# A change to a kernel

A Trainium2 kernel in raw Bass. Each change is traced through the code before it is run; then its result is given, and at the end why.

## The inputs

From the reference program:

~~~python
D_MODEL = 1024
BATCH = 1
SEQ = 1024
DEPTH = 2
DEC_BATCH = 8
DEC_SEQ = 8
PAST_LEN = 2048
PAGE_SIZE = 128
HEAD_DIM = 64
N_HEADS_A = 8
N_KV_A = 2
N_HEADS_B = 8
N_KV_B = 8
N_ATTN_HEADS = N_HEADS_A + N_HEADS_B
WINDOW_A = 128
DILATED_BRANCHES = ((128, 1), (512, 4), (2048, 16))
WINDOW_B = 2048
BLK = 128
POOL_WINDOWS = (2, 4, 8, 16)
N_POOL_GROUPS = 4
POOL_GROUP = D_MODEL // N_POOL_GROUPS
POOL_CTX = 15
D_FF = 4 * D_MODEL
N_ATTN_LAYERS = (DEPTH + 1) // 2
N_POOL_LAYERS = DEPTH // 2
RMS_EPS = 1e-6
NEG = -1e30
Q_A = N_HEADS_A * HEAD_DIM
Q_B = N_HEADS_B * HEAD_DIM
KV_A_W = N_KV_A * HEAD_DIM
KV_B_W = N_KV_B * HEAD_DIM
D_IN = Q_A + Q_B + 2 * KV_A_W + 2 * KV_B_W
D_MIX = Q_A + Q_B
kernel_name = "hybrid_swa_sink_dilated_pool_decoder_step"
_drawn_inputs = setup_inputs
def setup_inputs(seed: int = 0) -> dict:
    key = jax.random.key(seed)
    ks = jax.random.split(key, 16)
    nrm = jax.random.normal
    f32 = jnp.float32
    buf_a = min(WINDOW_A, PAST_LEN)
    buf_b = min(WINDOW_B, PAST_LEN)
    return {
        'x_prompt': nrm(ks[0], (BATCH, SEQ, D_MODEL), f32),
        'x_sample': nrm(ks[1], (DEC_BATCH, DEC_SEQ, D_MODEL), f32),
        'cache_a_k': nrm(ks[2], (N_ATTN_LAYERS, DEC_BATCH, buf_a, N_KV_A, HEAD_DIM), f32),
        'cache_a_v': nrm(ks[3], (N_ATTN_LAYERS, DEC_BATCH, buf_a, N_KV_A, HEAD_DIM), f32),
        'cache_b_k': nrm(ks[4], (N_ATTN_LAYERS, DEC_BATCH, buf_b, N_KV_B, HEAD_DIM), f32),
        'cache_b_v': nrm(ks[5], (N_ATTN_LAYERS, DEC_BATCH, buf_b, N_KV_B, HEAD_DIM), f32),
        'state_pool': nrm(ks[6], (N_POOL_LAYERS, DEC_BATCH, POOL_CTX, D_MODEL), f32),
        'norm_g': 1.0 + 0.05 * nrm(ks[7], (DEPTH, 4, D_MODEL), f32),
        'attn_w_in': nrm(ks[8], (N_ATTN_LAYERS, D_MODEL, D_IN), f32) * D_MODEL ** -0.5,
        'attn_w_out': nrm(ks[9], (N_ATTN_LAYERS, D_MIX, D_MODEL), f32) * D_MIX ** -0.5,
        'attn_sinks': 0.5 * nrm(ks[10], (N_ATTN_LAYERS, N_HEADS_A), f32),
        'pool_w': nrm(ks[11], (N_POOL_LAYERS, N_POOL_GROUPS, POOL_GROUP, POOL_GROUP), f32) * POOL_GROUP ** -0.5,
        'pool_scale': 1.0 + 0.1 * nrm(ks[12], (N_POOL_LAYERS, D_MODEL), f32),
        'mlp_w1': nrm(ks[13], (DEPTH, D_MODEL, D_FF), f32) * D_MODEL ** -0.5,
        'mlp_w2': nrm(ks[14], (DEPTH, D_FF, D_MODEL), f32) * D_FF ** -0.5,
    }
def setup_inputs(seed=0):
    import zlib
    import numpy as np
    out = dict(_drawn_inputs(seed))
    spreads = {}
    factors = {}
    for name, (base, spread) in spreads.items():
        noise = np.random.default_rng([zlib.crc32(name.encode()), seed]).standard_normal(out[name].shape)
        drawn = base * np.exp(spread * noise) if base else spread * noise
        out[name] = __import__('jax').numpy.asarray(drawn.astype(out[name].dtype))
    for name, factor in factors.items():
        out[name] = (out[name] * factor).astype(out[name].dtype)
    return out
~~~

## The kernel

This version passes the check below. Parts that the changes do not touch are left out, as marked.

~~~python
from contextlib import ExitStack
from dataclasses import dataclass, field
import numpy as np
import concourse.bass as bass
from concourse import mybir
F32 = mybir.dt.float32
F32R = mybir.dt.float32r
BF16 = mybir.dt.bfloat16
ALU = mybir.AluOpType
ACT = mybir.ActivationFunctionType
AX = mybir.AxisListType
P = 128
D = 1024
# ... lines 14 to 17 left out
NS = NB * NQ
TOK = SEQ + NS
PT = SEQ // P
NT = PT + 1
TOKEN_CHUNKS = ((0, 384), (384, 384), (768, 320))
HD = 64
# ... lines 24 to 34 left out
FAR = PAST - 512
FAR_TILES = FAR // 2 // P
NEAR_TILES = 512 // P
CT = FAR_TILES + NEAR_TILES
# ... lines 39 to 49 left out
def shape_constants():
# ... lines 51 to 54 left out
    rows = np.empty((CT, P), np.int64)
# ... lines 56 to 101 left out
class Core:
# ... lines 103 to 114 left out
    def at(self, name, offset, shape, dt=F32):
        return self.nc.alloc_sbuf_tensor_at(name, shape, dt, offset=offset)
    def sem(self, name):
        self.stage_sems.append(self.nc.alloc_semaphore(name=name))
        return self.stage_sems[-1]
# ... lines 120 to 127 left out
    def banks(self, first, n, width=512):
        return self.ps[:, first:first + n, :].rearrange("p a b -> p (a b)")[:, 0:n * 512 if width == 512 else width]
    def feature_banks(self, first):
        return self.banks(first, 2).rearrange("p (k c) -> p k c", k=KT)
# ... lines 132 to 151 left out
def root(core, pool, ms, rstd, shifted, ready, t):
    nc = core.nc
    col = slice(t, t + 1)
    nc.gpsimd.tensor_scalar(ms[:, col], ms[:, col], EPS, None, ALU.add).then_inc(shifted, 1)
    pool.wait_ge(shifted, t + 1)
    nc.gpsimd.tensor_tensor(rstd[:, col], ms[:, col], core.minus_half[:], ALU.pow).then_inc(ready, 1)
class PreNorm:
    def __init__(self, core, tag, gain, junk):
        self.gain, self.junk = gain, junk
        self.ms, self.rstd = core.stat(), core.stat()
        self.gain_in = core.sem(tag + "gain_in")
        self.squared = core.sem(tag + "squared")
        self.ms_shifted = core.sem(tag + "ms_shifted")
        self.rstd_ready = core.sem(tag + "rstd_ready")
        self.normed = core.sem(tag + "normed")
    def square(self, nc, act, x, t):
        if t >= 1:
            act.wait_ge(self.squared, t)
        nc.scalar.activation(self.junk, x, ACT.Square, scale=1.0 / 32,
                             accum_out=self.ms[:, t:t + 1]).then_inc(self.squared, 1)
    def root(self, core, pool, t):
        pool.wait_ge(self.squared, t + 1)
        root(core, pool, self.ms, self.rstd, self.ms_shifted, self.rstd_ready, t)
    def scale(self, nc, dve, x, out, t):
        if t == 0:
            dve.wait_ge(self.gain_in, 16)
        dve.wait_ge(self.rstd_ready, t + 1)
        nc.vector.scalar_tensor_tensor(out, x, self.rstd[:, t:t + 1], self.gain, ALU.mult, ALU.mult).then_inc(self.normed, 1)
class Turned:
# ... lines 181 to 188 left out
    def turn(self, core, pe, pre, t):
        pe.wait_ge(pre.normed, t + 1)
        n = len(self.ps)
        if t >= n:
            pe.wait_ge(self.lo_done, t - n + 1)
        for k in range(KT):
            last = core.nc.tensor.transpose(self.ps[t % n][:, k, :], self.xn[:, t % 2, k * P:(k + 1) * P],
                                            core.identity[:])
        last.then_inc(self.turned, 1)
    def take_hi(self, nc, act, t):
        act.wait_ge(self.turned, t + 1)
        c, new = new_columns(t)
        nc.scalar.activation(self.xT_hi[:, :, c], self.ps[t % len(self.ps)][:, :, new], ACT.Copy).then_inc(self.hi_done, 1)
    def take_lo(self, nc, dve, t):
        dve.wait_ge(self.hi_done, t + 1)
        c, new = new_columns(t)
        nc.vector.tensor_tensor(self.xT_lo[:, :, c], self.ps[t % len(self.ps)][:, :, new],
                                self.xT_hi[:, :, c].bitcast(F32), ALU.subtract).then_inc(self.lo_done, 1)
def in_project(core, x_src, gain, w_in, xT_hi, xT_lo, qT, kaT, kbT, v, outs):
# ... lines 208 to 212 left out
    with ExitStack() as mem:
# ... lines 214 to 235 left out
        def k_store(n, t):
            rows = slice(0, P) if t < PT else slice(P - NS, P)
# ... lines 238 to 250 left out
        with nc.Block() as block:
            @block.sync
            def _(sp):
                def load_x(t):
                    if t >= xs:
                        sp.wait_ge(pre.normed, t - xs + 1)
                    for rows, src in token_rows(*x_src, t):
                        sp.dma_start(x[rows, t % xs, :], src).then_inc(x_in[t % xs], 16)
                load_x(0)
                sp.dma_start(pre.gain, gain.partition_broadcast(P)).then_inc(pre.gain_in, 16)
# ... lines 261 to 285 left out
            def _(act):
# ... lines 287 to 293 left out
                def square(t):
                    act.wait_ge(x_in[t % xs], 16 * (t // xs + 1 + (t == PT)))
                    pre.square(nc, act, x[:, t % xs, :], t)
                def store_keys(i):
                    if (piece := k_store(*divmod(i, NT))) is not None:
                        dst, rows, cols = piece
                        act.wait_ge(kv_taken, i + 1)
                        act.dma_start(dst, k_rows[rows, i % ks, cols]).then_inc(k_stored[i % ks], 16)
# ... lines 302 to 391 left out
            def _(pe):
                def turn(i):
                    n = i // NT
                    pe.wait_ge(kv_taken, i + 1)
                    if i >= 2:
                        pe.wait_ge(kT_taken, i - 1)
                    for j in range(1 if n == 0 else 2):
                        last = nc.tensor.transpose(core.ps[:, i % 2, j * P:(j + 1) * P],
                                                   k_rows[:, i % ks, j * P:(j + 1) * P], core.identity[:])
                    last.then_inc(k_turned, 1)
# ... lines 402 to 449 left out
def cache_pair(cache, b, x):
    if x < FAR_TILES // 2:
        return cache[b].rearrange("(t m s e) c -> t m s (e c)", m=32, s=8, e=2)[x, :, 0:4, :]
    first = FAR + (x - FAR_TILES // 2) * 2 * P
    return cache[b, first:first + 2 * P, :].rearrange("(p e) c -> p (e c)", e=2)
def prompt_attention(core, qT, kaT, kbT, v, prompt_bias, sinks, keys):
# ... lines 456 to 460 left out
    with ExitStack() as mem:
# ... lines 462 to 565 left out
        with nc.Block() as block:
            @block.sync
            def _(sp):
                sp.dma_start(bias[:, 0:NH * WA], prompt_bias[:, 0:NH * WA]).then_inc(tables_in[0], 16)
                sp.dma_start(sink_b[:], sinks.partition_broadcast(P)).then_inc(tables_in[0], 16)
# ... lines 571 to 622 left out
            def _(dve):
                def take_outputs(u):
# ... lines 625 to 630 left out
                    nc.vector.tensor_tensor(qT[:, 4 * group:4 * group + 4, i * P:(i + 1) * P],
                                            core.ps[:, 6 + group, :].rearrange("p (j c) -> p j c", j=4),
                                            spread[:, x % 2, :].rearrange("p (j c) -> p j c", j=4), ALU.mult).then_inc(o_taken, 1)
                dve.wait_ge(tables_in[0], 32)
                nc.vector.tensor_scalar(neg_sink[:], sink_b[:], -1.0, None, ALU.mult).then_inc(sink_ready, 1)
                dve.wait_ge(sink_ready, 1)
                for step in range(STEPS + 1):
                    if step < U:
# ... lines 639 to 653 left out
                        nc.vector.tensor_tensor_reduce(probs[:, u % SB, 0:w], score_ps(u), table, -0.125, start,
                                                       ALU.add, ALU.min, least[:, i, d:d + 1]).then_inc(biased, 1)
# ... lines 656 to 673 left out
            def _(pe):
                def scores(u):
# ... lines 676 to 682 left out
                    for q, k in ((q_hi, k_hi), (q_hi, k_lo), (q_lo, k_hi)):
                        for c, kc, w in score_chunks(u):
                            for half in range(2):
                                rows = slice(half * HD, (half + 1) * HD)
# ... lines 687 to 691 left out
                def turn(n):
                    u, g, k = groups[n]
                    if n >= 2:
                        wait_for_copy(n - 2)
                    if is_spread(n):
                        i, j, _ = parts_of(u)
                        pe.wait_ge(rden_ready, u // NH + 1)
                        for p in range(4):
                            for half in range(2):
                                d = 2 * (j - 3 + p) + half
                                last = nc.tensor.matmul(core.ps[half * HD:(half + 1) * HD, 4 + n % 2, p * P:(p + 1) * P],
                                                        rden[:, i, d:d + 1].to_broadcast([P, HD]), core.identity[:],
                                                        start=True, stop=True)
                        last.then_inc(turned, 1)
                        return
                    if g == 0:
                        pe.wait_ge(exped, u + 2)
                    for half in range(2):
                        for t in range(k):
                            c = (half * k + t) * P
                            last = nc.tensor.transpose(core.ps[:, 4 + n % 2, c:c + P],
                                                       probs[:, (u + half) % SB, (g + t) * P:(g + t + 1) * P],
                                                       core.identity[:])
                    last.then_inc(turned, 1)
# ... lines 716 to 757 left out
def sample_attention(core, mem, qT, kaT, kbT, v, cache, sinks, bias_b, bias_a, keys):
# ... lines 759 to 808 left out
    PG = [(0, 4), (4, 4), (8, 3), (None, 2)]
# ... lines 810 to 815 left out
    at = {x: n for n, x in enumerate(order)}
# ... lines 817 to 822 left out
    def copy_entry(copy, n):
# ... lines 824 to 828 left out
        first, count = PG[x]
# ... lines 830 to 845 left out
    def sync(sp):
# ... lines 847 to 864 left out
        for h in range(NH):
            sp.dma_start(sink[h * NQ:(h + 1) * NQ, :],
                         sinks[h:h + 1].partition_broadcast(NQ)).then_inc(tables_in, 16)
# ... lines 868 to 902 left out
    def vector(dve):
# ... lines 904 to 909 left out
        def softmax(b):
# ... lines 911 to 917 left out
            nc.vector.tensor_tensor_reduce(pb[:, x, 0:W], score_b[:, 0:W], table_b[:, 0:W], 0.125, NEG,
                                           ALU.add, ALU.max, m_cache[:, b, 0:1]).then_inc(cache_biased, 1)
            nc.vector.tensor_tensor_reduce(pa[:, x, 0:P], score_a[:, 0:P], table_a[:, 0:P], 0.125, sink[:, 0:1],
                                           ALU.add, ALU.max, m_cache[0:HQ, b, 1:2]).then_inc(cache_biased, 1)
            dve.wait_ge(cache_biased, 2 * (b + 1))
            nc.vector.tensor_tensor_reduce(pb[:, x, own], score_b[:, W:W + NQ], table_b[:, W:W + NQ], 0.125,
                                           m_cache[:, b, 0:1], ALU.add, ALU.max, m[:, b, 0:1]).then_inc(biased, 1)
# ... lines 925 to 928 left out
            nc.vector.tensor_scalar(neg_m[:, b], m[:, b], -1.0, None, ALU.mult).then_inc(negated, 1)
        def normaliser(b):
            dve.wait_ge(exped, b + 1)
            nc.vector.tensor_tensor(den_sum[:, b], den[:, b, 0:2], den[:, b, 2:4], ALU.add).then_inc(den_ready, 1)
            dve.wait_ge(den_ready, 2 * b + 1)
            nc.vector.tensor_tensor(den_sum[0:HQ, b, 1:2], den_sum[0:HQ, b, 1:2], den[0:HQ, b, 4:5],
                                    ALU.add).then_inc(den_ready, 1)
            dve.wait_ge(den_ready, 2 * b + 2)
            nc.vector.reciprocal(rden[:, b], den_sum[:, b]).then_inc(rden_ready, 1)
        def o_copy(b):
# ... lines 939 to 943 left out
            nc.vector.tensor_scalar(o[0:HQ, P:2 * P], core.ps[0:HQ, 3, P:2 * P], rden[0:HQ, b, 1:2], None,
                                    ALU.mult).then_inc(o_copied, 1)
        def o_take(b):
            dve.wait_ge(o_turned, b + 1)
            for half in range(2):
                rows = slice(half * HD, (half + 1) * HD)
# ... lines 950 to 958 left out
        for half in range(2):
            rows = slice(half * HD, (half + 1) * HD)
# ... lines 961 to 985 left out
    def tensor(pe):
# ... lines 987 to 1021 left out
        def turn_probs(b):
            pe.wait_ge(exped, b + 1)
            for g, (first, count) in enumerate(PG):
                n = at["prob", b, g]
                bank_free(n)
                for x in range(count):
                    if first is None:
                        last = nc.tensor.transpose(core.ps[:, bank(n), x * HQ:(x + 1) * HQ],
                                                   pa[:, b % 2, x * P:(x + 1) * P], core.identity[0:HQ, 0:HQ])
                    else:
                        last = nc.tensor.transpose(core.ps[:, bank(n), x * P:(x + 1) * P],
                                                   pb[:, b % 2, (first + x) * P:(first + x + 1) * P],
# ... lines 1034 to 1068 left out
PLACES = [0, PT] + list(range(1, PT))
class Norm:
    def __init__(self, core, tag, gain, junk):
        self.gain, self.junk = gain, junk
        self.ms, self.rstd = core.stat(), core.stat()
        self.gain_in = core.sem(tag + "gain_in")
        self.squared = core.sem(tag + "squared")
# ... lines 1076 to 1085 stand in the diff
        root(core, pool, self.ms, self.rstd, self.ms_shifted, self.rstd_ready, q)
    def scale(self, nc, dve, x, out, q, rows=slice(0, P)):
        if q == 0:
            dve.wait_ge(self.gain_in, 16)
        dve.wait_ge(self.rstd_ready, q + 1)
        nc.vector.scalar_tensor_tensor(out, x, self.rstd[rows, q:q + 1], self.gain[rows], ALU.mult,
                                       ALU.mult).then_inc(self.scaled, 1)
class Residual:
# ... lines 1094 to 1098 left out
    def load(self, sp, src, q):
        for rows, piece in token_rows(*src, PLACES[q]):
            sp.dma_start(self.x(q)[rows, :], piece).then_inc(self.x_in[q % len(self.slots)], 16)
# ... lines 1102 to 1105 left out
class Mlp:
    PARTS = 2 * NT
    def __init__(self, core, tag, w1, w2, sb, xT_hi, xT_lo):
        self.core, self.nc = core, core.nc
# ... lines 1110 to 1118 left out
        self.squared = core.sem(tag + "squared")
# ... lines 1120 to 1135 left out
    def load(self, sp, b, n, ahead=0, first=False):
# ... lines 1137 to 1140 left out
        if not first:
# ... lines 1142 to 1150 left out
    def split_hi(self, act, b, n, ahead=0, first=False):
        m = 8 * ahead + n
        act.wait_ge(self.raw_in[n % 2], b * 64 + 16 * (m // 2 + 1))
        if n in (3, 4, 5, 6):
            if not first:
                act.wait_ge(self.part_ready, b * self.PARTS)
        elif not first:
            act.wait_ge(self.up_ready, b * 4 + (4 * ahead + (3 if n == 7 else n) - 1))
        self.nc.scalar.activation(self.split_into(n)[0], self.raw_view(n), ACT.Copy).then_inc(self.hi_done, 1)
    def hidden_hi(self, act, b, i, first=False):
# ... lines 1161 to 1164 left out
        for j, (c, w) in enumerate(TOKEN_CHUNKS):
            n = 3 * i + j
            if not (first and n < 2):
                act.wait_ge(self.squared, b * 12 + (n - 1))
# ... lines 1169 to 1171 left out
            nc.scalar.activation(sb.h_hi[:, i, c:c + w], sb.relu[:, n % 2, 0:w], ACT.Square).then_inc(self.square_hi, 1)
# ... lines 1173 to 1186 left out
        self.act_block(act, 0, first=True)
# ... lines 1188 to 1194 left out
    def hidden_lo(self, dve, b, i):
        nc, sb = self.nc, self.sb
        for j, (c, w) in enumerate(TOKEN_CHUNKS):
            n = 3 * i + j
            dve.wait_ge(self.relu_done, b * 12 + (n + 1))
            nc.vector.tensor_tensor(sb.square[:, n % 2, 0:w], sb.relu[:, n % 2, 0:w], sb.relu[:, n % 2, 0:w],
                                    ALU.mult).then_inc(self.squared, 1)
            dve.wait_ge(self.squared, b * 12 + (n + 1))
# ... lines 1203 to 1224 left out
    def add_part(self, dve, b, n):
        dve.wait_ge(self.part_ready, b * self.PARTS + (n + 1))
        part = self.y_part(n)
        self.nc.vector.tensor_tensor(part, part, self.core.ps[:, 6 + n % 2, :], ALU.add).then_inc(self.part_added, 1)
    def wait_tile_added(self, eng, tile):
        eng.wait_ge(self.part_added, (NBLK - 1) * self.PARTS + 2 * (DOWN_TILES.index(tile) + 1))
    def take_sample(self, dve):
        dve.wait_ge(self.summed, 1)
        self.nc.vector.tensor_copy(self.sb.y[P - NS:P, PT, :], self.core.banks(4, 2)[P - NS:P, :]).then_inc(
# ... lines 1234 to 1274 left out
    def down(self, pe, b, first=False):
# ... lines 1276 to 1304 left out
    def pe_blocks(self, pe):
        self.up(pe, 0, 1, first=True)
# ... lines 1307 to 1309 left out
        self.down(pe, 0, first=True)
# ... lines 1311 to 1318 left out
class TrunkMemory:
# ... lines 1320 to 1328 left out
    square: object = None
OUT_TILES = [0, 1, PT] + list(range(2, PT))
def trunk(core, sample, qT, qT_offset, xT_hi, xT_lo, ins, gains, tables, x_in, x1, x3, outs):
    nc = core.nc
    KB = 1024
    end = 2 * KT * TOK * 4
    XT_HI, XT_LO = core.base, core.base + end // 2
    W1 = core.base + end
    RAW = W1 + 16 * KB
    ROWS = RAW + 8 * KB
    HID = ROWS + 16 * KB
    W2 = HID + FFB * (TOK + NS + SEQ) * 4
    RS = W2 + 32 * KB
    Y = RS + 4 * 384 * 4
    sb = TrunkMemory()
    for s in range(2):
        sb.w1_hi.append(core.at(f"t_w1_hi{s}", W1 + s * 8 * KB, [P, KT, P], F32R))
        sb.w1_lo.append(core.at(f"t_w1_lo{s}", W1 + s * 8 * KB + 4 * KB, [P, KT, P], F32R))
    sb.raw = core.at("t_raw", RAW, [P, 2, D])
    sb.h_hi = core.at("t_h_hi", HID, [P, FFB, TOK + NS], F32R)
    sb.h_lo = core.at("t_h_lo", HID + FFB * (TOK + NS) * 4, [P, FFB, SEQ], F32R)
    sb.w2_hi = core.at("t_w2_hi", W2, [P, FFB, D], F32R)
    sb.w2_lo = core.at("t_w2_lo", W2 + 16 * KB, [P, FFB, D], F32R)
    sb.relu = core.at("t_relu", RS, [P, 2, 384])
    sb.square = core.at("t_square", RS + 2 * 384 * 4, [P, 2, 384])
    sb.y = y = core.at("t_y", Y, [P, NT, D])
    rows = core.at("t_rows", ROWS, [P, 4, D])
    more_rows = core.at("t_more_rows", XT_HI, [P, 2, D])
    before = core.at("t_before", XT_HI + 8 * KB, [NB * CTX, D])
    scale_b = core.at("t_pool_scale", XT_HI + 12 * KB, [P, D])
    band = core.at("t_band", XT_HI + 16 * KB, [P, 4, 3, P])
    own = core.at("t_own", XT_HI + 22 * KB, [P, 4, NS])
    ctx = core.at("t_ctx", XT_HI + 23 * KB, [NB * CTX, 4, NS])
    yT = core.at("t_yT", XT_LO, [P, KT, TOK])
# ... lines 1363 to 1368 stand in the diff
    o_lo = core.at("o_lo", qT_offset, [P, KT, TOK], F32R)
    wo_hi = core.at("wo_hi", HID, [P, KT, D], F32R)
    out_gains = core.at("out_gains", HID + 32 * KB, [P, 2, D])
    wo_lo = core.at("wo_lo", HID + 40 * KB, [P, KT, D], F32R)
    wo_raw = core.at("wo_raw", HID + 40 * KB, [P, KT, D])
    out_xn = core.at("out_xn", W1 + 8 * KB, [P, 2, D])
    y_sample = core.at("out_y_sample", Y, [P, D])
    out_junk = core.at("out_junk", Y + 4 * KB, [P, D], BF16)
    assert Y + 6 * KB <= qT_offset and HID + 72 * KB == Y
    slots = [rows[:, s, :] for s in range(4)] + [more_rows[:, s, :] for s in range(2)]
    m0 = Mlp(core, "m0_", ins["mlp_w1"][0], ins["mlp_w2"][0], sb, xT_hi, xT_lo)
    m1 = Mlp(core, "m1_", ins["mlp_w1"][1], ins["mlp_w2"][1], sb, xT_hi, xT_lo)
    junk_rows = core.at("t_junk", RS, [P, 2, D], BF16)
    junk = [junk_rows[:, s, :] for s in range(2)]
    post0 = Norm(core, "m0_post_", sb.raw[:, 0, :], junk[0])
    pre_pool = Norm(core, "pm_pre_", sb.raw[:, 1, :], junk[1])
    post_pool = Norm(core, "pm_post_", mix_gains[:, 0, :], junk[0])
    pre1 = Norm(core, "m1_pre_", mix_gains[:, 1, :], junk[1])
    post1 = Norm(core, "m1_post_", sb.raw[:, 0, :], junk[0])
# ... lines 1388 to 1406 left out
    x3_added = core.sem("x3_added")
# ... lines 1408 to 1410 left out
    scale_in = core.sem("pm_scale_in")
    weights_in = core.sem("pm_weights_in")
    weights_scaled = core.sem("pm_weights_scaled")
    band_in = core.sem("pm_band_in")
    tables_in = core.sem("pm_tables_in")
    state_copied = core.sem("pm_state_copied")
# ... lines 1417 to 1422 stand in the diff
    xT_lo_done = core.sem("m1_xT_lo_done")
    reach = max(POOL_W)
    ALL_PARTS = NBLK * Mlp.PARTS
    def rows_of(q):
        return slice(P - NS, P) if PLACES[q] == PT else slice(0, P)
# ... lines 1428 to 1436 stand in the diff
    turn_ps = core.feature_banks(2)
    W_OUT_ORDER = (3, 4, 5, 6, 7, 0, 1, 2)
    W_OUT_EARLY = 5
    def w_out_pieces(i):
        k = W_OUT_ORDER[i]
        if k >= KT // 2:
            return [(slice(0, P), ins["attn_w_out"][k * P:(k + 1) * P, :])]
        return [(slice(h * HD, (h + 1) * HD), ins["attn_w_out"][(k + 4 * h) * HD:(k + 4 * h + 1) * HD, :])
# ... lines 1445 to 1447 left out
    def out_rows(j):
        return slice(P - NS, P) if OUT_TILES[j] == PT else slice(0, P)
    def out_ps(j):
        return core.banks((4, 6, 0, 4, 6, 4, 6, 4, 6)[j], 2)
    def out_x(j):
        return rows[:, 2 + j % 2, :]
    def o_columns(j):
        t = OUT_TILES[j]
        return slice(t * P, (t + 1) * P) if t < PT else slice(SEQ, TOK)
    def o_slot(j):
        return (0, 1, None, 0, 1, 0, 1, 0, 1)[j]
    with nc.Block() as block:
        @block.sync
        def _(sp):
# ... lines 1462 to 1464 left out
            def load_x(j):
                if j >= 2:
                    sp.wait_ge(x1_stored[j % 2], 16 * (j // 2))
                    sp.wait_ge(out_pre.scaled, j - 1)
# ... lines 1469 to 1482 left out
            sp.dma_start(out_post.gain, gains[1].partition_broadcast(P)).then_inc(out_post.gain_in, 16)
            sp.dma_start(out_pre.gain, gains[2].partition_broadcast(P)).then_inc(out_pre.gain_in, 16)
            m0.load(sp, 0, 1, first=True)
            sp.wait_ge(out_ready, 3)
            m0.load(sp, 0, 0, first=True)
# ... lines 1488 to 1497 left out
            sp.dma_start(post0.gain, gains[3].partition_broadcast(P)).then_inc(post0.gain_in, 16)
            sp.dma_start(pre_pool.gain, gains[4].partition_broadcast(P)).then_inc(pre_pool.gain_in, 16)
            sp.wait_ge(m0.up_ready, NBLK * 4)
            res0.load(sp, x1, 4)
# ... lines 1502 to 1507 stand in the diff
            res0.load(sp, x1, 5)
            for b in range(NB):
                sp.dma_start(outs["sample_pool"][b, 0:CTX - NQ, :],
                             ins["state_pool"][b * CTX + NQ:(b + 1) * CTX, :]).then_inc(state_copied, 16)
            sp.wait_ge(pre_pool.scaled, 2)
# ... lines 1513 to 1523 left out
            sp.dma_start(post_pool.gain, gains[5].partition_broadcast(P)).then_inc(post_pool.gain_in, 16)
            sp.dma_start(pre1.gain, gains[6].partition_broadcast(P)).then_inc(pre1.gain_in, 16)
            sp.wait_ge(pre_pool.scaled, NT)
            m1.load(sp, 0, 0, first=True)
            m1.load(sp, 0, 1, first=True)
            sp.dma_start(outs["prompt_pool"], res0.x(NT - 1)[P - CTX:P, :]).then_inc(pool_stored, 16)
            for q in range(NT):
                sp.wait_ge(x3_added, q + 1)
                for r, piece in stored_rows(*x3, PLACES[q]):
                    sp.dma_start(piece, y[r, PLACES[q], :]).then_inc(x3_stored, 16)
            m1.loads(sp)
# ... lines 1535 to 1538 left out
            sp.wait_ge(m1.lo_done, NBLK * 8)
            sp.dma_start(post1.gain, gains[7].partition_broadcast(P)).then_inc(post1.gain_in, 16)
            sp.wait_ge(m1.up_ready, NBLK * 4)
# ... lines 1542 to 1545 left out
                for r, piece in stored_rows(outs["y_prompt"], outs["y_sample"], PLACES[q]):
                    sp.dma_start(piece, y[r, PLACES[q], :]).then_inc(out_stored, 16)
                if q + len(slots) < NT:
                    res1.load(sp, x3, q + len(slots))
            sp.wait_ge(state_copied, 16 * NB)
# ... lines 1551 to 1559 stand in the diff
            for j in range(3, NT):
                out_post.root(core, pool, j)
# ... lines 1562 to 1573 stand in the diff
            for q in (1, 2):
                pre_pool.root(core, pool, q)
# ... lines 1576 to 1587 stand in the diff
            pool.wait_ge(pre1.scaled, NT)
            nc.gpsimd.memset(y[:], 0.0).then_inc(m1.y_zero, 1)
            for q in range(NT):
                post1.root(core, pool, q)
        @block.scalar
        def _(act):
            def square_y(m, post, q):
                m.wait_whole(act, q)
                post.square(nc, act, y[:, PLACES[q], :], q)
            def square_x2(q):
                act.wait_ge(x2_added, q + 1)
                pre_pool.square(nc, act, y[:, PLACES[q], :], q)
            def take_pooled(q):
                act.wait_ge(pooled, q + 1)
                c = columns(q)
                nc.scalar.activation(yT[:, :, c], pooled_ps(q)[:, :, 0:c.stop - c.start], ACT.Copy).then_inc(yT_ready, 1)
# ... lines 1604 to 1610 stand in the diff
                pre1.square(nc, act, y[r, PLACES[q], :], q, r)
            def take_hi(q):
                act.wait_ge(turned, q + 1)
                c, new = new_columns(PLACES[q])
                nc.scalar.activation(xT_hi[:, :, c], turned_ps(q)[:, :, new], ACT.Copy).then_inc(xT_hi_done, 1)
            def split_o(j):
                if o_slot(j) is None:
# ... lines 1618 to 1630 left out
            def square_out(j):
# ... lines 1632 to 1636 left out
                out_post.square(nc, act, out_ps(j)[r, :], j, r)
            def square_x1(j):
                r = out_rows(j)
                act.wait_ge(x1_added, j + 1)
                out_pre.square(nc, act, out_x(j)[r, :], j, r)
# ... lines 1642 to 1657 left out
            act.wait_ge(out_post.squared, 1)
            square_out(1)
            act.wait_ge(out_post.squared, 2)
# ... lines 1661 to 1664 left out
            act.wait_ge(out_pre.squared, 1)
            square_x1(1)
            act.wait_ge(out_pre.squared, 2)
# ... lines 1668 to 1670 left out
            act.wait_ge(out_post.squared, 3)
            square_x1(2)
            for j in range(3, NT):
                act.wait_ge(out_pre.squared, j)
# ... lines 1675 to 1678 left out
                act.wait_ge(out_post.squared, j + 1)
                square_x1(j)
                if j == 5:
                    m0.split_hi(act, 0, 0, first=True)
            take_out_hi(NT - 1)
            m0.split_hi(act, 0, 1, first=True)
            m0.act_blocks(act)
            for q in range(3):
                square_y(m0, post0, q)
            square_x2(0)
            square_y(m0, post0, 3)
            square_x2(1)
            square_x2(2)
            square_y(m0, post0, 4)
            square_x2(3)
# ... lines 1694 to 1723 stand in the diff
            for q in range(NT):
                square_y(m1, post1, q)
        @block.vector
        def _(dve):
            def scale_y(post, q):
                yt = y[:, PLACES[q], :]
                post.scale(nc, dve, yt, yt, q)
            def add_x1(q):
                yt = y[:, PLACES[q], :]
                dve.wait_ge(post0.scaled, q + 1)
                res0.wait_loaded(dve, q)
                nc.vector.tensor_tensor(yt, yt, res0.x(q), ALU.add).then_inc(x2_added, 1)
# ... lines 1736 to 1742 stand in the diff
                    add_x1(0)
                elif n == 5:
                    scale_y(post0, 1)
                elif n == 6:
                    add_x1(1)
                    scale_y(post0, 2)
                elif n == 7:
                    pool_input(0)
                    add_x1(2)
                elif n == 8:
                    pool_input(1)
                    scale_y(post0, 3)
                elif n == 9:
                    add_x1(3)
                    pool_input(2)
                elif n >= 10 and n % 2 == 0:
# ... lines 1759 to 1774 stand in the diff
                    dve.wait_ge(turned, q - 2)
                pre1.scale(nc, dve, y[r, PLACES[q], :], xn[r, q % 3, :], q, r)
            def take_lo(q):
                dve.wait_ge(xT_hi_done, q + 1)
                c, new = new_columns(PLACES[q])
                nc.vector.tensor_tensor(xT_lo[:, :, c], turned_ps(q)[:, :, new], xT_hi[:, :, c].bitcast(F32),
                                        ALU.subtract).then_inc(xT_lo_done, 1)
            def add_x3(q):
                yt = y[:, PLACES[q], :]
                dve.wait_ge(post1.scaled, q + 1)
                res1.wait_loaded(dve, q)
                nc.vector.tensor_tensor(yt, yt, res1.x(q), ALU.add).then_inc(out_added, 1)
            def finish1(p):
                if p == 2:
                    scale_y(post1, 0)
                    m1.take_sample(dve)
                    add_x3(0)
                elif p == 3:
# ... lines 1793 to 1795 left out
                elif p >= 4:
                    scale_y(post1, p - 1)
                    add_x3(p - 1)
            def split_o(j):
                dve.wait_ge(o_hi_done, j + 1)
                x = qT[:, :, o_columns(j)]
                if o_slot(j) is None:
# ... lines 1803 to 1810 left out
            def add_y(j):
# ... lines 1812 to 1815 left out
                out_post.scale(nc, dve, out_ps(j)[r, :], yn, j, r)
                dve.wait_ge(out_post.scaled, j + 1)
                dve.wait_ge(out_x_in[j % 2], 16 * (j // 2 + 1))
                nc.vector.tensor_tensor(x, x, yn, ALU.add).then_inc(x1_added, 1)
            def mlp_input(j):
                r = out_rows(j)
                dve.wait_ge(x1_added, j + 1)
                out_pre.scale(nc, dve, out_x(j)[r, :], out_xn[r, j % 2, :], j, r)
# ... lines 1824 to 1869 left out
                m0.add_part(dve, 0, n)
            with dve.Fori(1, NBLK - 1) as b:
                m0.dve_block(dve, b)
            m0.dve_block(dve, NBLK - 1, last=True)
            for n in range(2 * NT + 4):
# ... lines 1875 to 1889 stand in the diff
                m1.split_lo(dve, 0, n)
            m1.hidden_lo(dve, 0, 1)
            m1.split_lo(dve, 0, 0, 1)
            m1.hidden_lo(dve, 0, 2)
            m1.split_lo(dve, 0, 1, 1)
            m1.hidden_lo(dve, 0, 3)
            dve.wait_ge(m1.y_zero, 1)
            for n in range(Mlp.PARTS):
                m1.add_part(dve, 0, n)
            with dve.Fori(1, NBLK - 1) as b:
                m1.dve_block(dve, b)
            m1.dve_block(dve, NBLK - 1, last=True)
            for p in range(NT):
                m1.add_part(dve, NBLK - 1, 2 * p)
                m1.add_part(dve, NBLK - 1, 2 * p + 1)
# ... lines 1905 to 1907 left out
        def _(pe):
            def pooling(q):
                t = PLACES[q]
                pe.wait_ge(pre_pool.scaled, q + 1)
                if q >= 2:
                    pe.wait_ge(yT_ready, q - 1)
# ... lines 1914 to 1919 left out
                for f in range(KT):
                    fc, g = slice(f * P, (f + 1) * P), f // 2
                    if t == 0:
                        parts = [(x[:, fc], band[:, g, 0, :])]
                    elif t < PT:
# ... lines 1925 to 1929 left out
                                              stop=(j == len(parts) - 1))
                op.then_inc(pooled, 1)
            def mix(q):
                pe.wait_ge(yT_ready, q + 1)
# ... lines 1934 to 1942 stand in the diff
                    for k in range(2):
                        op = nc.tensor.matmul(z_of(q)[r, g * 256:(g + 1) * 256], yT[:, 2 * g + k, columns(q)],
                                              pool_w[:, 2 * g + k, :], start=(k == 0), stop=(k == 1))
# ... lines 1946 to 1953 stand in the diff
                for k in range(KT):
                    op = nc.tensor.transpose(turned_ps(q)[:, k, r], xn[r, q % 3, k * P:(k + 1) * P], core.identity[r, r])
                op.then_inc(turned, 1)
# ... lines 1957 to 1962 stand in the diff
                    passes = ((o_sample[:, k, :], wo_hi[:, i]), (o_sample[:, k, :], wo_lo[:, wo_slot(i)]))
                else:
                    hi, lo = o_hi[:, o_slot(j), k, :], o_lo[:, k, o_columns(j)]
                    passes = ((hi, wo_hi[:, i]), (hi, wo_lo[:, wo_slot(i)]), (lo, wo_hi[:, i]))
# ... lines 1967 to 1978 left out
            def turn_out(j):
                pe.wait_ge(out_pre.scaled, j + 1)
# ... lines 1981 to 1993 left out
            for j in range(2, NT):
                pe.wait_ge(o_lo_done, j + 1)
                if j >= 3:
                    pe.wait_ge(out_post.scaled, (j - 3 if j < 5 else j - 2) + 1)
# ... lines 1998 to 2009 left out
            pe.wait_ge(out_lo_done, 7)
            m0.up_chunk(1)
            turn_out(NT - 1)
            pe.wait_ge(out_lo_done, NT)
# ... lines 2014 to 2031 stand in the diff
            pe.wait_ge(xT_lo_done, 4)
            m1.up_chunk(0, range(0, 4))
            turn(6)
            m1.up_chunk(0, range(4, KT))
            pe.wait_ge(xT_lo_done, 7)
            m1.up_chunk(1, range(0, 4))
            turn(7)
            turn(8)
            m1.up_chunk(1, range(4, KT))
            pe.wait_ge(xT_lo_done, NT)
            m1.up_chunk(2).then_inc(m1.up_ready, 1)
            pe.wait_ge(post_pool.scaled, NT)
            m1.pe_blocks(pe)
            m1.last_down(pe, lambda p: None)
def build(nc, ins, tables, outs, scratch):
    xp, xs = ins["x_prompt"], ins["x_sample"]
    gains = ins["norm_g"]
    x1, x3 = (scratch[n] for n in ("x1", "x3"))
    halves = lambda x: (x[0:SEQ, :], x[SEQ:TOK, :])
    with ExitStack() as ctx:
        core = Core(nc, ctx)
        start(core, tables)
        core.end_stage()
        with ExitStack() as attention:
            qT = core.sb("qT", [P, KT, TOK], F32, attention, side="right")
            qT_offset = nc.sbuf_top
            with ExitStack() as mem:
# ... lines 2059 to 2061 left out
                with ExitStack() as inner:
                    xT_hi, xT_lo = (core.sb(n, [P, KT, TOK], F32R, inner) for n in ("a_xT_hi", "a_xT_lo"))
                    in_project(core, (xp, xs), gains[0], ins["attn_w_in"], xT_hi, xT_lo, qT, kaT, kbT, v, outs)
# ... lines 2065 to 2074 left out
            trunk(core, sample, qT, qT_offset, xT_hi, xT_lo, ins, gains, tables, (xp, xs), halves(x1), halves(x3), outs)
            core.end_stage()
def kernel(**inputs):
# ... lines 2078 to 2080 left out
    shapes = {
        "x_prompt": (SEQ, D), "x_sample": (NS, D),
        "cache_a_k": (NB, P, P), "cache_a_v": (NB, P, P),
        "cache_b_k": (NB, PAST, NH * HD), "cache_b_v": (NB, PAST, NH * HD),
        "state_pool": (NB * CTX, D), "norm_g": (8, D), "attn_w_in": (D, 2304), "attn_w_out": (D, D),
        "attn_sinks": (NH,), "pool_w": (D, 256), "pool_scale": (D,),
        "mlp_w1": (2, D, DFF), "mlp_w2": (2, DFF, D),
    }
    arrays, ins, tables, outs, scratch = {}, {}, {}, {}, {}
    for name, shape in shapes.items():
        arrays[name] = np.ascontiguousarray(np.asarray(inputs[name]).reshape(shape))
        ins[name] = nc.dram_tensor(name, shape, F32, kind="ExternalInput").ap()
# ... lines 2093 to 2095 left out
    results = {
        "y_prompt": ((SEQ, D), (1, SEQ, D)), "y_sample": ((NS, D), (NB, NQ, D)),
# ... lines 2098 to 2111 left out
~~~

## The check

Each version is built for the chip and then run in the instruction-level simulator with its race detector on. The run must end, and the outputs must be finite and agree with the reference within bounds. A version can fail by a data race, a semaphore race, a deadlock, NaN or inf, wrong values, a read of memory that it has not written, or a refusal by the build. The simulator fills memory that was never written with NaN and refuses most reads of bytes that still belong to an earlier tile.

## Change 1, to the kernel above

~~~diff
--- before.py
+++ after.py
@@ -1076,10 +1076,10 @@
         self.ms_shifted = core.sem(tag + "ms_shifted")
         self.rstd_ready = core.sem(tag + "rstd_ready")
         self.scaled = core.sem(tag + "scaled")
-    def square(self, nc, act, x, q, rows=slice(0, P)):
+    def square(self, nc, act, x, q, rows=slice(0, P), junk=None):
         if q >= 1:
             act.wait_ge(self.squared, q)
-        nc.scalar.activation(self.junk[rows], x, ACT.Square, scale=1.0 / 32,
+        nc.scalar.activation((self.junk if junk is None else junk)[rows], x, ACT.Square, scale=1.0 / 32,
                              accum_out=self.ms[rows, q:q + 1]).then_inc(self.squared, 1)
     def root(self, core, pool, q):
         pool.wait_ge(self.squared, q + 1)
@@ -1363,6 +1363,9 @@
     pool_w = core.at("t_pool_w", W1 + 8 * KB, [P, KT, 256])
     zn = core.at("t_zn", W2, [P, 2, D])
     xn = core.at("t_xn", W2 + 8 * KB, [P, 3, D])
+    early_gain = core.at("t_early_gain", XT_HI + 24 * KB, [P, D])
+    early_zn = core.at("t_early_zn", XT_HI + 28 * KB, [P, D])
+    early_junk = core.at("t_early_junk", XT_HI + 32 * KB, [P, D], BF16)
     mix_gains = core.at("t_mix_gains", W2 + 20 * KB, [P, 2, D])
     o_hi = core.at("o_hi", ROWS, [P, 2, KT, P], F32R)
     o_sample = core.at("o_sample", RAW, [P, KT, P], F32R)
@@ -1417,6 +1420,7 @@
     pool_stored = core.sem("pm_pool_stored")
     pooled = core.sem("pm_pooled")
     yT_ready = core.sem("pm_yT_ready")
+    early_gain_in = core.sem("pm_early_gain_in")
     z_ready = core.sem("pm_z_ready")
     turned = core.sem("m1_turned")
     xT_hi_done = core.sem("m1_xT_hi_done")
@@ -1428,9 +1432,10 @@
     def pooled_ps(q):
         return core.feature_banks(2 * (q % 2))
     def turned_ps(q):
-        return core.feature_banks(6 if q in (5, 7) else 2)
+        return core.feature_banks(6 if q in (5, 7) else 0 if q in (1, 3) else 2)
+    EARLY_Z = 3
     def z_of(q):
-        return core.banks(4 + 2 * (q % 2), 2)
+        return core.banks(4 if q < EARLY_Z else 4 + 2 * (q % 2), 2)
     def columns(q):
         t = PLACES[q]
         return slice(t * P, t * P + (P if t < PT else NS))
@@ -1502,6 +1507,7 @@
             sp.dma_start(band[:], tables["pool_band"].rearrange("p (g a c) -> p g a c", g=4, a=3)).then_inc(band_in, 16)
             sp.dma_start(pool_w[:], ins["pool_w"].rearrange("(k p) n -> p k n", p=P)).then_inc(weights_in, 16)
             sp.dma_start(scale_b[:], ins["pool_scale"].partition_broadcast(P)).then_inc(scale_in, 16)
+            sp.dma_start(early_gain[:], gains[5].partition_broadcast(P)).then_inc(early_gain_in, 16)
             sp.dma_start(own[:], tables["pool_own"].rearrange("p (g c) -> p g c", g=4)).then_inc(tables_in, 16)
             sp.dma_start(ctx[:], tables["pool_ctx"].rearrange("p (g c) -> p g c", g=4)).then_inc(tables_in, 16)
             sp.dma_start(before[:], ins["state_pool"]).then_inc(tables_in, 16)
@@ -1551,9 +1557,6 @@
             sp.wait_ge(out_stored, 16 * NT)
         @block.gpsimd
         def _(pool):
-            def scale_weights(k):
-                nc.gpsimd.tensor_tensor(pool_w[:, k::2, :], pool_w[:, k::2, :],
-                                        scale_b[:].rearrange("p (g c) -> p g c", g=4), ALU.mult).then_inc(weights_scaled, 1)
             sample.gpsimd(pool)
             for norm, j in ((out_post, 0), (out_post, 1), (out_pre, 0), (out_pre, 1), (out_post, 2), (out_pre, 2)):
                 norm.root(core, pool, j)
@@ -1562,12 +1565,7 @@
                 out_pre.root(core, pool, j)
             pool.wait_ge(out_ready, NT)
             nc.gpsimd.memset(y[:], 0.0).then_inc(m0.y_zero, 1)
-            post0.root(core, pool, 0)
-            pool.wait_ge(weights_in, 16)
-            pool.wait_ge(scale_in, 16)
-            scale_weights(0)
-            scale_weights(1)
-            for q in (1, 2):
+            for q in range(3):
                 post0.root(core, pool, q)
             pre_pool.root(core, pool, 0)
             post0.root(core, pool, 3)
@@ -1576,12 +1574,16 @@
             post0.root(core, pool, 4)
             pre_pool.root(core, pool, 3)
             for q in range(5, NT):
+                if q >= 6:
+                    post_pool.root(core, pool, q - 6)
                 post0.root(core, pool, q)
                 pre_pool.root(core, pool, q - 1)
             pre_pool.root(core, pool, NT - 1)
-            for q in range(NT):
+            for q in range(EARLY_Z):
+                pre1.root(core, pool, q)
+            for q in range(EARLY_Z, NT):
                 post_pool.root(core, pool, q)
-                if q >= 1:
+                if q > EARLY_Z:
                     pre1.root(core, pool, q - 1)
             pre1.root(core, pool, NT - 1)
             pool.wait_ge(x3_stored, 16 * NT)
@@ -1604,7 +1606,7 @@
             def square_z(q):
                 act.wait_ge(z_ready, q + 1)
                 r = rows_of(q)
-                post_pool.square(nc, act, z_of(q)[r, :], q, r)
+                post_pool.square(nc, act, z_of(q)[r, :], q, r, early_junk if q < EARLY_Z else None)
             def square_x3(q):
                 act.wait_ge(x3_added, q + 1)
                 r = rows_of(q)
@@ -1694,30 +1696,35 @@
             for p in range(5, NT):
                 for q in {5: (0,), 6: (1, 2), 7: (3,), 8: (4,)}[p]:
                     take_pooled(q)
+                if p >= 6:
+                    square_z(p - 6)
                 square_y(m0, post0, p)
                 square_x2(p - 1)
             take_pooled(5)
             square_x2(NT - 1)
             act.wait_ge(post0.squared, NT)
-            square_z(0)
+            act.wait_ge(pre_pool.squared, NT)
             take_pooled(6)
-            square_z(1)
+            for q in range(EARLY_Z):
+                square_x3(q)
+            square_z(3)
             take_pooled(7)
-            act.wait_ge(pre_pool.squared, NT)
-            square_x3(0)
+            square_z(4)
+            square_x3(3)
             take_pooled(8)
-            for q in range(2, NT + 3):
-                if q < NT:
-                    square_z(q)
-                if q <= NT:
-                    square_x3(q - 1)
-                if q >= 3:
-                    take_hi(q - 3)
-                if q == 4:
+            for q in range(5, NT):
+                square_z(q)
+                for t in (0, 1) if q == 5 else (q - 4,):
+                    take_hi(t)
+                square_x3(q - 1)
+                if q == 5:
                     m1.split_hi(act, 0, 0, first=True)
-                if q == NT:
-                    act.wait_ge(z_ready, NT)
-                    m1.split_hi(act, 0, 1, first=True)
+            take_hi(5)
+            square_x3(NT - 1)
+            for q in range(6, NT):
+                take_hi(q)
+            act.wait_ge(z_ready, NT)
+            m1.split_hi(act, 0, 1, first=True)
             act.wait_ge(turned, NT)
             act.wait_ge(pre1.scaled, NT)
             m1.act_blocks(act)
@@ -1736,7 +1743,9 @@
             def pool_input(q):
                 pre_pool.scale(nc, dve, y[:, PLACES[q], :], res0.x(q), q)
             def finish0(n):
-                if n == 3:
+                if n in (1, 2):
+                    scale_weights(n - 1)
+                elif n == 3:
                     m0.take_sample(dve)
                 elif n == 4:
                     scale_y(post0, 0)
@@ -1759,16 +1768,33 @@
                     if n // 2 <= NT:
                         scale_y(post0, n // 2 - 1)
                         add_x1(n // 2 - 1)
+                    if n // 2 in (6, 7, 8):
+                        add_z(n // 2 - 6)
                 elif n >= 10:
                     pool_input(n // 2 - 2)
             def add_z(q):
                 r = rows_of(q)
                 yt = y[r, PLACES[q], :]
-                if q >= 2:
+                normed = early_zn if q < EARLY_Z else zn[:, q % 2, :]
+                if q == 0:
+                    dve.wait_ge(early_gain_in, 16)
+                elif q < EARLY_Z:
+                    dve.wait_ge(x3_added, q)
+                elif q == EARLY_Z:
+                    dve.wait_ge(post_pool.gain_in, 16)
+                elif q >= EARLY_Z + 2:
                     dve.wait_ge(x3_added, q - 1)
-                post_pool.scale(nc, dve, z_of(q)[r, :], zn[r, q % 2, :], q, r)
+                gain = early_gain if q < EARLY_Z else post_pool.gain
+                dve.wait_ge(post_pool.rstd_ready, q + 1)
+                nc.vector.scalar_tensor_tensor(normed[r], z_of(q)[r, :], post_pool.rstd[r, q:q + 1], gain[r], ALU.mult,
+                                               ALU.mult).then_inc(post_pool.scaled, 1)
                 dve.wait_ge(post_pool.scaled, q + 1)
-                nc.vector.tensor_tensor(yt, yt, zn[r, q % 2, :], ALU.add).then_inc(x3_added, 1)
+                nc.vector.tensor_tensor(yt, yt, normed[r], ALU.add).then_inc(x3_added, 1)
+            def scale_weights(k):
+                dve.wait_ge(weights_in, 16)
+                dve.wait_ge(scale_in, 16)
+                nc.vector.tensor_tensor(pool_w[:, k::2, :], pool_w[:, k::2, :],
+                                        scale_b[:].rearrange("p (g c) -> p g c", g=4), ALU.mult).then_inc(weights_scaled, 1)
             def next_input(q):
                 r = rows_of(q)
                 if q >= 3:
@@ -1875,15 +1901,25 @@
                 if n < 2 * NT:
                     m0.add_part(dve, NBLK - 1, n)
                 finish0(n)
-            for q in range(NT + 3):
-                if q < NT:
-                    add_z(q)
-                if 1 <= q <= NT:
-                    next_input(q - 1)
-                if q >= 3:
-                    take_lo(q - 3)
-                if q == 4:
+            for q in range(EARLY_Z):
+                next_input(q)
+            add_z(3)
+            add_z(4)
+            next_input(3)
+            for q in range(5, NT - 1):
+                add_z(q)
+                for t in (0, 1) if q == 5 else (q - 4,):
+                    take_lo(t)
+                next_input(q - 1)
+                if q == 6:
                     m1.split_lo(dve, 0, 0)
+            add_z(NT - 1)
+            next_input(NT - 2)
+            take_lo(4)
+            take_lo(5)
+            next_input(NT - 1)
+            for q in range(6, NT):
+                take_lo(q)
             m1.split_lo(dve, 0, 1)
             m1.hidden_lo(dve, 0, 0)
             for n in range(2, 8):
@@ -1934,9 +1970,11 @@
                 if q == 0:
                     pe.wait_ge(weights_scaled, 2)
                     pe.wait_ge(m0.sample_taken, 1)
-                if q == 1:
+                elif q < EARLY_Z:
+                    pe.wait_ge(post_pool.scaled, q)
+                elif q == EARLY_Z:
                     pe.wait_ge(m0.part_added, ALL_PARTS)
-                if q >= 2:
+                else:
                     pe.wait_ge(post_pool.scaled, q - 1)
                 r = rows_of(q)
                 for g in range(4):
@@ -1946,8 +1984,8 @@
                 op.then_inc(z_ready, 1)
             def turn(q):
                 pe.wait_ge(pre1.scaled, q + 1)
-                if q >= 1:
-                    pe.wait_ge(xT_lo_done, q if q < 5 else q - 1)
+                if q >= 2:
+                    pe.wait_ge(xT_lo_done, q - 1)
                 if q == 5:
                     pe.wait_ge(post_pool.scaled, NT - 1)
                 r = rows_of(q)
@@ -1957,6 +1995,8 @@
             def during_down(p):
                 for q in {4: (0,), 5: (1, 2), 6: (3,), 7: (4,), 8: (5,)}.get(p, ()):
                     pooling(q)
+                if 5 <= p < 5 + EARLY_Z:
+                    mix(p - 5)
             def multiply(j, i):
                 k = W_OUT_ORDER[i]
                 if OUT_TILES[j] == PT:
@@ -2014,18 +2054,20 @@
             m0.up_chunk(2).then_inc(m0.up_ready, 1)
             m0.pe_blocks(pe)
             m0.last_down(pe, during_down)
-            mix(0)
             pooling(6)
-            mix(1)
+            mix(3)
             pooling(7)
-            mix(2)
+            mix(4)
             pooling(8)
-            mix(3)
+            mix(5)
             pe.wait_ge(yT_ready, NT)
-            mix(4)
-            for q in range(5, NT):
-                turn(q - 5)
-                mix(q)
+            turn(0)
+            turn(1)
+            mix(6)
+            turn(2)
+            mix(7)
+            turn(3)
+            mix(8)
             turn(4)
             turn(5)
             pe.wait_ge(m1.lo_done, 1)
~~~

### Trace

1. Hunks in order.
- `Norm.square` gets an optional `junk`.
- Three SBUF tensors are added in XT_HI: `early_gain` at +24 KB, `early_zn` at +28 KB, `early_junk` at +32 KB.
- One semaphore is added, `early_gain_in`.
- `turned_ps` uses banks 0-1 for q = 1, 3. `z_of` uses banks 4-5 for q = 0..2.
- sync gains one gain load.
- gpsimd loses `scale_weights`, and its roots are reordered.
- scalar moves `square_z(0..2)` into the last down pass and reorders its tail.
- vector gains `scale_weights` at n = 1, 2 and `add_z(0..2)` at n = 12, 14, 16. Its tail is reordered.
- tensor runs `mix(0..2)` in `during_down(5..7)`. The waits of `mix` and `turn` change, and the tail is reordered.

2. Space. One xT tensor is 8*1088*4 = 34816 bytes, exactly 34 KB. `band` ends at 22 KB, `own` at 23, and `ctx` (4*64*4 = 1024 bytes) at 24. The new ones fill 24-28, 28-32 and 32-34 KB (1024 BF16 elements). The last ends exactly at XT_LO, where `yT` begins, so there is no overlap.

3. Could the new bytes still be m0's xT_hi? The `early_gain` load follows `sp.wait_ge(m0.up_ready, NBLK * 4)`. `early_junk` is first written after `z_ready` 1, and `early_zn` after `rstd_ready` 1. Both descend from `mix(0)`, which PE issues after all ups; matmuls complete in order.

4. Could `take_hi(0)` overwrite the early buffers while they are in use? Scalar runs `square_x3(2)` first, which waits `x3_added` 3, so `add_z(2)` has read `early_zn` and `early_gain`. For `early_junk`, `square_z(3)` waits `squared` 3. `band`, `own` and `before` are read by poolings that precede `turn(0)` on PE, and `take_hi(0)` waits `turned` 1.

5. `scale_weights` on vector waits `weights_in` and `scale_in`. Both operands are fp32 SBUF tensors [128,4,256] on all partitions, legal for `tensor_tensor`. The two calls touch disjoint k. In the printed sync lines the loads need only `up_ready`, so n = 1 cannot wait on its own successor. `mix(0)` waits `weights_scaled` 2.

6. Junk buffers. post0 and post_pool share `junk[0]`, so an early `square_z` into it would overlap `square_y`; it goes to `early_junk`, serialised by `post_pool.squared`. `square_z(3)` returns to `junk[0]` after `act.wait_ge(post0.squared, NT)`. pre1 takes `junk[1]` after `act.wait_ge(pre_pool.squared, NT)`, which now precedes the first `square_x3`.

7. Banks during the down pass. Parts use 6 and 7 (`6 + n % 2`), poolings 0-3, the sample sum 4-5. `mix(0)` waits `sample_taken` (n = 3). `mix(1)` waits `scaled` 1 and `mix(2)` waits 2, so vector has read z before the overwrite; the scalar read precedes through `rstd_ready`. `mix(3)` uses 6-7 and waits `part_added` ALL_PARTS. `mix(4)` returns to 4-5 with `scaled` 3.

8. Liveness in the down pass. At p=5, `mix(0)` needs `yT_ready` 1, from scalar's `take_pooled(0)`. At p=6, scalar does `take_pooled(1)`, `(2)`, `square_z(0)`; gpsimd does `pre_pool.root(4)` and then `post_pool.root(0)`; vector at n = 12 does `scale_y(5)`, `add_x1(5)`, `add_z(0)`. PE's `mix(1)` waits `post_pool.scaled` 1, hence vector n = 12, hence part 12, which is tile p=6. Is `during_down(6)` called after parts 12 and 13? The body of `last_down` is left out. If it came before part 12, this would be a cycle; if after, it is not. The poolings need only parts of earlier tiles, so they do not decide it. Nothing printed contradicts the order that lets it run.

9. Under that order, the next trips. `square_y(6)` needs part 13 added, at n = 13, after `add_z(0)`, which needs only the earlier `square_z(0)`. n = 14 needs `post_pool.root(1)` from `square_z(1)` from `mix(1)`: met. Part 15 needs the bank of part 13, freed before n = 14. n = 16 needs `square_z(2)` from `mix(2)`, issued at p=7 before part 16: met. n = 18 needs `post0.root(8)`, behind `post_pool.root(2)`: met. n = 21 needs `square_x2(8)` after `take_pooled(5)`: met.

10. Could `add_z(0)` write y tile 0 under a reader? `square_x2(0)` and `pool_input(0)` both lie in the chain pre_pool.scaled → pooled → yT_ready → z_ready → rstd_ready. `early_zn` reuse is covered by `dve.wait_ge(x3_added, q)` for q = 1, 2.

11. W2 reuse. `next_input(0)` writes `xn` slot 0 after vector has waited on all `part_ready` values, so the down matmuls have finished. `add_z(3)` writes `zn[:, 1]`, with `post_pool.gain_in` awaited. `add_z(5)` reuses that slot with `x3_added` 4, and `add_z(6)` has 5.

12. Tail, q = 3 to 5. `next_input(3)` waits `turned` 1. PE must pass `mix(5)` (`scaled` 4, given by `add_z(3)`), `pooling(8)` and `yT_ready` 9. Scalar reaches `take_pooled(8)` after `square_x3(3)`, needing `x3_added` 4. No cycle. `turn(0)` takes banks 2-3 and `turn(1)` banks 0-1, both emptied by `yT_ready` NT.

13. Tail banks. `turn(2)` waits `xT_lo_done` 1 (bank 2, tile 0); `turn(3)` waits 2 (bank 0, tile 1); `turn(4)` waits 3 (tile 2). `turn(5)` uses banks 6-7 and waits `scaled` 8, so z 7 is read. `turn(6)` waits 5, `turn(7)` 6, `turn(8)` 7: each names the last tile on its banks. `up_chunk(0)` follows `xT_lo_done` 4, past tiles 1 and 3 on banks 0-1.

14. Tail liveness. `add_z(5)` comes from `square_z(5)` from `mix(5)`. `take_lo(0)` and `(1)` follow `take_hi(0)` and `(1)`. `next_input(4)` needs `turned` 2. `mix(8)` needs `scaled` 7 from `add_z(6)`. `next_input(7)` needs `turned` 5, from `turn(4)` with `pre1.scaled` 5 and `xT_lo_done` 3. `next_input(8)` needs `turned` 6, from `turn(5)` with `scaled` 8. gpsimd's alternation `post_pool.root(q)`, `pre1.root(q-1)` matches scalar's `square_z(q)`, `square_x3(q-1)`.

15. `take_lo(q)` overwrites `yT` columns. It touches only tile q, whose `mix` is finished; `mix(6..8)` read other columns. `xn` slot q % 3 is guarded by `turned` q-2. `split_hi(0,1)` keeps `z_ready` NT before overwriting `pool_w`.

16. Weighing. No race, wrong operand or stale read appears in the printed lines. The riskiest new access is `mix(1)` overwriting banks 4-5 inside the down pass, closed by `pe.wait_ge(post_pool.scaled, q)`. The residual doubt is a deadlock if the unseen `last_down` calls its hook before the tile's parts. The forecast is a pass.

Verdict before the run: it passes the check (chance of passing: 80 in 100).

### Result

The version passed the check. It also gave the right result on a Trainium2 chip.

## Why change 1 passed

A near version deadlocked:

~~~text
DeadlockException: Deadlock detected!
simulate(): machine quiescent with 33 timeline(s) still parked — deadlock:
  core 0 I-12964: parked on SemWait { wait: SyncWait { sync_type: semaphore, id: 244, ant_name: Some("m1_xT_lo_done"), wait_mode: sem_ge_imm, wait_value: Some(1), wait_reg: None }, receive_overhead_ns: 29 }
  core 0 I-6161: parked on SemWait { wait: SyncWait { sync_type: semaphore, id: 227, ant_name: Some("x3_added"), wait_mode: sem_ge_imm, wait_value: Some(6), wait_reg: None }, receive_overhead_ns: 0 }
[cut]
~~~

From that version to this one (the hunks that bear on the fault; 2 others are left out):

~~~diff
--- before.py
+++ after.py
@@ -1433,5 +1433,5 @@
         return core.feature_banks(2 * (q % 2))
     def turned_ps(q):
-        return core.feature_banks(6 if q in (5, 7) else 2)
+        return core.feature_banks(6 if q in (5, 7) else 0 if q in (1, 3) else 2)
     EARLY_Z = 3
     def z_of(q):
@@ -1902,14 +1905,20 @@
                 next_input(q)
             add_z(3)
+            add_z(4)
             next_input(3)
-            for q in range(4, NT + 3):
-                if q < NT:
-                    add_z(q)
+            for q in range(5, NT - 1):
+                add_z(q)
+                for t in (0, 1) if q == 5 else (q - 4,):
+                    take_lo(t)
+                next_input(q - 1)
                 if q == 6:
                     m1.split_lo(dve, 0, 0)
-                for t in {4: (), 5: (0,), 6: (1, 2)}.get(q, (q - 4,)) if q < NT else {9: (5,), 10: (6,), 11: (7, 8)}[q]:
-                    take_lo(t)
-                if q < NT:
-                    next_input(q)
+            add_z(NT - 1)
+            next_input(NT - 2)
+            take_lo(4)
+            take_lo(5)
+            next_input(NT - 1)
+            for q in range(6, NT):
+                take_lo(q)
             m1.split_lo(dve, 0, 1)
             m1.hidden_lo(dve, 0, 0)
@@ -1976,6 +1985,6 @@
             def turn(q):
                 pe.wait_ge(pre1.scaled, q + 1)
-                if q >= 1:
-                    pe.wait_ge(xT_lo_done, q if q < 5 else q - 1)
+                if q >= 2:
+                    pe.wait_ge(xT_lo_done, q - 1)
                 if q == 5:
                     pe.wait_ge(post_pool.scaled, NT - 1)
@@ -2052,11 +2061,10 @@
             pooling(8)
             mix(5)
-            pe.wait_ge(yT_ready, NT - 1)
+            pe.wait_ge(yT_ready, NT)
             turn(0)
+            turn(1)
             mix(6)
-            turn(1)
             turn(2)
             mix(7)
-            pe.wait_ge(yT_ready, NT)
             turn(3)
             mix(8)
~~~

The easiest place to break is the tail, where PE and VectorE pass turned tiles back and forth. The rule comes from the code: no wait may depend on work queued behind it on the engine that must supply it.

In the near version `turned_ps` gave tiles 0 and 1 the same banks, so `turn(1)` waited for `xT_lo_done` 1. VectorE queued `add_z(4)`, `next_input(4)`, `add_z(5)`, `take_lo(0)`. `next_input(4)` waits `turned` 2, which only `turn(1)` gives, while `take_lo(0)`, which gives `xT_lo_done` 1, stands behind it. The message shows `m1_xT_lo_done` at `wait_value: Some(1)`, likely PE in `turn(1)`. `x3_added` parked at 6 agrees: five adds finished and `add_z(5)` was never reached. The message names neither engine, and VectorE's own parked wait is in the cut part.

Here `0 if q in (1, 3)` puts tile 1 on banks 0-1, and `if q >= 2:` frees `turn(1)` of any `xT_lo_done` wait. `turn(0)` and `turn(1)` run together, giving `turned` 2. VectorE also takes both low parts before `next_input(4)`. Banks 0-1 last held `pooling(8)`; `pe.wait_ge(yT_ready, NT)`, moved ahead of both turns, shows it was copied out.

The trace in hindsight. The forecast was right. Steps 12 to 14 decided it: they place `turn(0)` and `turn(1)` on separate banks emptied by `yT_ready` 9, and give `next_input(4)` its `turned` 2 without a cycle, exactly where the near version stuck. Step 8 rested on the left-out body of `last_down`, namely that the hook for p=6 runs after parts 12 and 13; the finished run settles that no cycle forms there. Step 16 named `mix(1)` as the riskiest access, and no run shows a version without that wait.

To carry over. When a change reorders a software pipeline across engines, write each engine's queue in order and check, for every semaphore wait, that the supplying instruction does not stand behind a wait on the waiter's own later work; two tiles sharing a PSUM bank pair can add such a wait.
